# A change to a kernel

A Trainium2 kernel in Tile. Each change is traced through the code before it is run; then its result is given, and at the end why.

## The inputs

From the reference program:

~~~python
D_MODEL = 1024
BATCH = 1
SEQ = 1024
DEPTH = 2
GRID_W = 64
CTX_LEN = 256
NORM_EPS = 1e-6
N_BRANCH = 3
BRANCH_W = D_MODEL // 2
NA_HEAD_DIM = 64
NA_HEADS = BRANCH_W // NA_HEAD_DIM
NA_WIN_ROWS = 8
NA_WIN_COLS = 16
GLA_HEADS = 4
GLA_DV = BRANCH_W // GLA_HEADS
GLA_DK = GLA_DV // 2
GLA_GATE_RANK = 16
GLA_GATE_TAU = 16.0
RET_HEADS = 4
RET_DV = BRANCH_W // RET_HEADS
RET_DK = RET_DV // 2
RET_DECAY_FWD = 5.0
RET_DECAY_BWD = 5.5
CHUNK = 64
ROPE_BASE = 10000.0
IN_SPLITS = (
    NA_HEADS * NA_HEAD_DIM, NA_HEADS * NA_HEAD_DIM, NA_HEADS * NA_HEAD_DIM,
    GLA_HEADS * GLA_DK, GLA_HEADS * GLA_DK, GLA_HEADS * GLA_DV, 2 * GLA_GATE_RANK,
    RET_HEADS * RET_DK, RET_HEADS * RET_DK, RET_HEADS * RET_DV,
    N_BRANCH * BRANCH_W, N_BRANCH * D_MODEL,
)
N_IN = sum(IN_SPLITS)
kernel_name = 'hybrid_na_gla_retention_prefix_dit'
_drawn_inputs = setup_inputs
def setup_inputs(seed: int = 0) -> dict:
    key = jax.random.key(seed)
    ks = jax.random.split(key, 18)
    L, D = DEPTH, D_MODEL
    nrm = lambda k, shape, s: jax.random.normal(k, shape, jnp.float32) * s
    return {
        'x': nrm(ks[0], (BATCH, SEQ, D), 1.0),
        'c': nrm(ks[1], (BATCH, D), 1.0),
        'ctx': nrm(ks[2], (BATCH, CTX_LEN, D), 1.0),
        'c_ctx': nrm(ks[3], (D,), 1.0),
        'w_mod': nrm(ks[4], (L, D, 3 * D), 0.5 * D ** -0.5),
        'b_mod': nrm(ks[5], (L, 3 * D), 0.02),
        'norm_w': 1.0 + nrm(ks[6], (L, D), 0.02),
        'w_in': nrm(ks[7], (L, D, N_IN), D ** -0.5),
        'na_q_norm': 1.0 + nrm(ks[8], (L, NA_HEAD_DIM), 0.02),
        'na_k_norm': 1.0 + nrm(ks[9], (L, NA_HEAD_DIM), 0.02),
        'na_rpb': nrm(ks[10], (L, NA_HEADS, 2 * NA_WIN_ROWS - 1, 2 * NA_WIN_COLS - 1), 0.1),
        'gla_w_gate': nrm(ks[11], (L, 2, GLA_GATE_RANK, GLA_HEADS * GLA_DK), GLA_GATE_RANK ** -0.5),
        'gla_b_gate': nrm(ks[12], (L, 2, GLA_HEADS * GLA_DK), 0.1),
        'gla_out_norm': 1.0 + nrm(ks[13], (L, GLA_HEADS * GLA_DV), 0.02),
        'ret_out_norm': 1.0 + nrm(ks[14], (L, RET_HEADS * RET_DV), 0.02),
        'w_branch': nrm(ks[15], (L, N_BRANCH, BRANCH_W, D), BRANCH_W ** -0.5),
        'w_out': nrm(ks[16], (L, D, D), D ** -0.5),
    }
def setup_inputs(seed=0):
    import zlib
    import numpy as np
    out = dict(_drawn_inputs(seed))
    spreads = {}
    factors = {'norm_w': 6.449,
     'na_q_norm': 8.0,
     'na_k_norm': 8.0,
     'na_rpb': 8.0,
     'gla_b_gate': 8.0,
     'gla_out_norm': 8.0,
     'ret_out_norm': 8.0}
    for name, (base, spread) in spreads.items():
        noise = np.random.default_rng([zlib.crc32(name.encode()), seed]).standard_normal(out[name].shape)
        drawn = base * np.exp(spread * noise) if base else spread * noise
        out[name] = jnp.asarray(drawn.astype(out[name].dtype))
    for name, factor in factors.items():
        out[name] = (out[name] * factor).astype(out[name].dtype)
    return out
~~~

## The kernel

This version passes the check below. Parts that the changes do not touch are left out, as marked.

~~~python
import math
from contextlib import ExitStack
import concourse.bass as bass
import concourse.tile as tile
from concourse import mybir
from concourse._compat import with_exitstack
F32 = mybir.dt.float32
F32R = mybir.dt.float32r
U8 = mybir.dt.uint8
AF = mybir.ActivationFunctionType
ALU = mybir.AluOpType
AX = mybir.AxisListType
PSUM = bass.MemoryType.PSUM
DRAM = bass.MemoryType.DRAM
P = 128
D = 1024
KD = 8
NLAT = 1024
NCTX = 256
NTOK = NLAT + NCTX
LT = NLAT // P
NT = NTOK // P
DEPTH = 2
EPS = 1e-6
BIG = 1.0e30
RET_G = [[math.exp(128.0 * math.log1p(-(2.0 ** -(off + h)))) for h in range(4)] for off in (5.0, 5.5)]
COL0 = (0, 8, 24, 40)
NCOL = (24, 32, 32, 24)
NA_M0, NA_M1 = 0.4, 0.65
BR_ORDER = (2, 1, 0)
def _next_f(c):
    return {8: 9, 9: 0}.get(c, c + 1 if c < 7 else None)
def _next_b(c):
    return None if c == 0 else c - 1
class Drv:
    def __init__(self):
        self.workers, self.lanes = [], []
        self.late, self.later, self.tail = [], [], []
        self.evq, self.evq_next = [], []
        self.gemm = None
        self.loader = None
        self.mult = 1.0
        self.n = 0
    def spawn(self, gen):
        w = {"g": gen, "done": False}
        self.workers.append(w)
        return w
    def lane(self, gen):
        w = {"g": gen, "done": False}
        self.lanes.append(w)
        return w
    def defer(self, fn):
        self.later.append(fn)
    @staticmethod
    def _adv(ws):
        for w in list(ws):
            try:
                next(w["g"])
            except StopIteration:
                w["done"] = True
                ws.remove(w)
    def slot(self, gemm=True):
# ... lines 63 to 81 left out
    def idle(self):
        return not (self.workers or self.late or self.later or self.evq or self.evq_next)
@with_exitstack
def hybrid_kernel(ctx: ExitStack, tc: tile.TileContext, A: dict, out: bass.AP):
    nc = tc.nc
    ctx.enter_context(tc.manual_schedule())
    pe, ve, sc, gp = nc.tensor, nc.vector, nc.scalar, nc.gpsimd
    drv = Drv()
    def dma(dst, src):
        nc.sync.dma_start(dst, src)
    def fv(ap):
        return ap.bitcast(F32)
    pc = ctx.enter_context(tc.tile_pool(name="pc", bufs=1))
    dr = ctx.enter_context(tc.tile_pool(name="dr", bufs=1, space=DRAM))
    pw = ctx.enter_context(tc.tile_pool(name="pw", bufs=4))
    pst = ctx.enter_context(tc.tile_pool(name="pst", bufs=8))
    pu_ = ctx.enter_context(tc.tile_pool(name="pu", bufs=10))
    pg = ctx.enter_context(tc.tile_pool(name="pg", bufs=3, space=PSUM))
    pa = ctx.enter_context(tc.tile_pool(name="pa", bufs=5, space=PSUM))
    def const(name, shape, dt=F32):
        t = pc.tile(list(shape), dt, tag=name, name=name)
        dma(t, A[name])
        return t
    ident = const("ident", [P, P])
    eps_t = pc.tile([P, 1], F32, tag="eps_t", name="eps_t")
    ve.memset(eps_t, EPS)
    mhalf = pc.tile([P, 4], F32, tag="mhalf", name="mhalf")
    ve.memset(mhalf, -0.5)
    def psa(name, shape=(P, 512)):
        return pa.tile(list(shape), F32, tag="a", name=name)
    def psg(name):
        return pg.tile([P, 512], F32, tag="g", name=name)
    def stg(name, dt=F32):
        return pst.tile([P, 512], dt, tag="w2", name=name)
    class Act:
        def __init__(self, name, pools, kd, ntok, dt=F32R, parts=2):
            pools = list(pools)
            self.kd, self.parts, self.ready, self.turn, self.slot = kd, parts, 0, 0, 0
            self.t = {}
            for tb, (t0, n) in enumerate(blocks(ntok)):
                per = 2048 // n
                units = [(x, k) for x in range(parts) for k in range(kd)]
                for i in range(0, len(units), per):
                    pool, tag = pools.pop(0)
                    tl = pool.tile([P, per, n], dt, tag=tag, name=f"{name}{tb}_{i}")
                    for j, u in enumerate(units[i:i + per]):
                        self.t[(tb,) + u] = (tl, j)
        def get(self, x, k, t0, n):
            tl, j = self.t[(t0 // 512, x, k)]
            o = t0 % 512
            return tl[:, j, o:o + n]
        def span(self, x, k0, nk, t0, n):
            tl, j = self.t[(t0 // 512, x, k0)]
            o = t0 % 512
            return tl[:, j:j + nk, o:o + n]
    U = (pu_, "u")
    def blocks(n):
        return [(t0, min(512, n - t0)) for t0 in range(0, n, 512)]
    csi = pc.tile([P, KD, 2], F32, tag="csi", name="csi")
    cfm = pc.tile([P, KD, 2], F32, tag="cfm", name="cfm")
    dma(cfm, A["c_fm"])
    sc.activation(csi, cfm, AF.Tanh, scale=0.5)
    ve.scalar_tensor_tensor(csi, csi, 1.0, cfm, op0=ALU.add, op1=ALU.mult)
    ve.tensor_scalar(csi, csi, 0.5, None, op0=ALU.mult)
    s_fm, sh_fm = [], []
    for l in range(DEPTH):
        s_fm.append(pc.tile([P, KD, 2], F32, tag=f"s_fm{l}", name=f"s_fm{l}"))
        sh_fm.append(pc.tile([P, KD, 2], F32, tag=f"sh_fm{l}", name=f"sh_fm{l}"))
    def mod_mm(pmw, l, c0, nh, ahead, evac):
# ... lines 151 to 153 left out
        for i in range(len(items) + ahead):
            if i < len(items):
                hf, k = items[i]
                wt = pmw.tile([P, 1024], F32, tag="wt", name="wt")
# ... lines 158 to 170 left out
    def mod_ss(l, pm, pmw, ahead=1):
        bm = pm.tile([P, 2, KD], F32, tag="bm", name="bm")
        dma(bm, A["b_mod_fm"][l])
        nw = pm.tile([P, KD], F32, tag="nw", name="nw")
        dma(nw, A["norm_w_fm"][l])
        msb = pm.tile([98, 512], F32, tag="msb", name="msb")
        ve.memset(msb, 0.0)
        def evac(hf, ps):
            for q in range(4):
                ve.tensor_copy(msb[32 * q:32 * q + 2, 256 * hf:256 * hf + 256], ps[32 * q:32 * q + 2, 0:256])
# ... lines 181 to 186 left out
        mm = pm.tile([P, 2, 4, 2, 2], F32, tag="mm", name="mm")
# ... lines 188 to 192 left out
        ve.tensor_scalar(s_fm[l], s_fm[l], 1.0, None, op0=ALU.add)
        ve.tensor_tensor(s_fm[l], s_fm[l], nw.unsqueeze(2).to_broadcast([P, KD, 2]), op=ALU.mult)
        mod_ready[l] = True
    mod_ready = [False, False]
    def mod_gate(l, pmw, gate_sb):
        def evac(hf, ps):
            for q in range(4):
                ve.tensor_copy(gate_sb[32 * q:32 * q + 2, :], ps[32 * q:32 * q + 2, 0:256])
        yield from mod_mm(pmw, l, 2048, 1, 1, evac)
    def norm_tile(mk, layer, t, src, h, pn):
        v = 0 if t < LT else 1
        xt, junk = mk()
# ... lines 205 to 210 left out
        ss = pn.tile([P, 3], F32, tag="ss", name="ss", bufs=4)
        sc.activation(junk, xt, AF.Square, accum_out=ss[:, 0:1])
# ... lines 213 to 247 left out
    class Group:
        def __init__(self, parts, kd):
            self.parts, self.kd = parts, kd
            self.w = sum(n for _, n in parts)
            self.hi, self.lo, self.raw = [], [], []
            self.done = False
        def h(self, k, c0, n):
            return self.hi[k // 4][:, k % 4, c0:c0 + n]
        def l(self, k, c0, n):
            return self.lo[k // 4][:, k % 4, c0:c0 + n]
    halves = []
    def add_group(parts, kd):
        g = Group(parts, kd)
        for k0 in range(0, kd, 4):
            halves.append((g, k0))
        return g
    prog = {"conv": 0, "dma": 0}
    def load_raw():
        n = prog["dma"]
        g, k0 = halves[n]
        raw = pw.tile([P, 4, 272], F32, tag="wraw", name=f"wraw{n}", bufs=2)
        o = 0
        for src, w in g.parts:
            dma(raw[:, :, o:o + w], src.rearrange("(k p) c -> p k c", p=P)[:, k0:k0 + 4, :])
            o += w
        g.raw.append(raw)
        prog["dma"] += 1
    def conv():
# ... lines 276 to 278 left out
        hi = pw.tile([P, 4, 272], F32R, tag="whi", name=f"whi{n}")
        lo = pw.tile([P, 4, 272], F32R, tag="wlo", name=f"wlo{n}")
# ... lines 281 to 288 left out
    def loader():
        wait = 0
        while prog["conv"] < len(halves):
            if prog["dma"] < len(halves) and prog["dma"] < prog["conv"] + 2:
                load_raw()
                wait = 2
            elif wait > 0:
                wait -= 1
            n = prog["conv"]
            if n < prog["dma"] and wait == 0 and (n < 4 or halves[n - 4][0].done):
                conv()
            yield
    def need(g):
        while len(g.hi) < g.kd // 4:
            if prog["dma"] <= prog["conv"]:
                load_raw()
            conv()
    QUANT = 6144
    acc = [0]
    def mms(ps, n, pairs, kd):
        tot = len(pairs) * kd
        i = 0
        for a, b in pairs:
            for k in range(kd):
                pe.matmul(ps, a(k), b(k), start=i == 0, stop=i == tot - 1)
                i += 1
                acc[0] += n
                if acc[0] >= QUANT * drv.mult and i < tot:
                    acc[0] = 0
                    yield
    def end_unit():
        if acc[0] >= QUANT * drv.mult * 0.75:
            acc[0] = 0
            return True
        return False
    def fm_unit(g, m, act, t0, nn, evac):
        ps = psg("fm")
        cs = m * P
        yield from mms(ps[:, :nn], nn,
                       ((lambda k: g.h(k, cs, P), lambda k: act.get(0, k, t0, nn)),
                        (lambda k: g.h(k, cs, P), lambda k: act.get(1, k, t0, nn)),
                        (lambda k: g.l(k, cs, P), lambda k: act.get(0, k, t0, nn))), g.kd)
        drv.evq_next.append(lambda: evac(m, t0, nn, ps[:, :nn]))
        if end_unit():
            yield
    def tm_unit(g, act, t, evac):
        ps = psg("tm")
        w = g.w
        yield from mms(ps[:, :w], w,
                       ((lambda k: act.get(0, k, t * P, P), lambda k: g.h(k, 0, w)),
                        (lambda k: act.get(0, k, t * P, P), lambda k: g.l(k, 0, w)),
                        (lambda k: act.get(1, k, t * P, P), lambda k: g.h(k, 0, w))), g.kd)
        drv.evq_next.append(lambda: evac(t, ps[:, :w]))
        if end_unit():
            yield
    flip = [0]
    def any_copy(dst, src):
        flip[0] ^= 1
        if flip[0]:
            ve.tensor_copy(dst, src)
        else:
            sc.copy(dst, src)
    def lane_join(ws):
        while any(not w["done"] for w in ws):
            yield
    xcur = [A["x"][t * P:(t + 1) * P, :] for t in range(LT)] + [A["ctx"][t * P:(t + 1) * P, :] for t in range(2)]
    L = []
    for layer in range(DEPTH):
        last = layer == DEPTH - 1
        nt_out = LT if last else NT
        w_in = A["w_in"][layer]
        def wcols(c0, n, w_in=w_in):
            return [(w_in[:, c0:c0 + n], n)]
        G = {}
# ... lines 363 to 366 left out
        G["nv"] = [add_group(wcols(1024, 256), KD), add_group(wcols(1280, 256), KD)]
        G["nqk"] = [add_group(wcols(p * P, P) + wcols(512 + p * P, P), KD) for p in range(4)]
        G["g"] = [add_group(wcols(5152 + 256 * i, 256), KD) for i in range(12)]
        G["z"] = {zi: add_group(wcols(3616 + 256 * zi, 256), KD) for zi in (2, 3, 4, 5, 0, 1)}
# ... lines 371 to 374 left out
        def dt_(nm, shape, layer=layer):
            return dr.tile(list(shape), F32, tag=f"{nm}_{layer}", name=f"{nm}_{layer}")
# ... lines 377 to 385 left out
        d["nk"] = dt_("nk", [512, NTOK])
        d["A"] = dt_("A", [NT, P, 512])
        d["done"] = {}
        L.append(d)
    xnew = [dr.tile([P, D], F32, tag=f"xn{t}", name=f"xn{t}") for t in range(NT)]
    def post(pool, ops, gain, o_d, c):
        junk = pool.tile([P, P], F32, tag="pjunk", name="pjunk", bufs=1)
        ss = pool.tile([P, 12], F32, tag="pss", name="pss", bufs=2)
        on = pool.tile([P, 4, P], F32, tag="pon", name="pon", bufs=1)
        osb = stg("posb")
        def squares():
            sc.copy(osb, ops)
            for h in range(4):
                sc.activation(junk, ops[:, h * P:(h + 1) * P], AF.Square, accum_out=ss[:, h:h + 1])
            gp.tensor_scalar(ss[:, 4:8], ss[:, 0:4], 1.0 / P, EPS, op0=ALU.mult, op1=ALU.add)
            gp.tensor_tensor(ss[:, 8:12], ss[:, 4:8], mhalf, op=ALU.pow)
        drv.tail.append(squares)
        yield
        yield
        ve.tensor_tensor(on, osb.rearrange("p (h d) -> p h d", h=4), ss[:, 8:12].unsqueeze(2).to_broadcast([P, 4, P]), op=ALU.mult)
        yield
        pt = psa("post_t", (P, 4, P))
        for h in range(4):
            pe.transpose(pt[:, h, :], on[:, h, :], ident)
        yield
        of = stg("pof")
        ve.tensor_tensor(of.rearrange("p (h t) -> p h t", h=4), pt, gain.unsqueeze(2).to_broadcast([P, 4, P]), op=ALU.mult)
        drv.defer(lambda: dma(o_d.rearrange("(h d) t -> d h t", d=P)[:, :, c * P:(c + 1) * P], of.rearrange("p (h t) -> p h t", h=4)))
    def load_gain(pool, key, layer):
        g = pool.tile([P, 4], F32, tag="gain", name="gain", bufs=1)
        dma(g, A[key][layer])
        ve.tensor_scalar(g, g, 0.25, None, op0=ALU.mult)
        return g
    def state_step(S, lohi, c, n, scal):
        for h in range(4):
            hs = slice(h * P, (h + 1) * P)
            ve.scalar_tensor_tensor(S[lohi, n, hs], S[lohi, c, hs], scal(h), S[lohi, n, hs], op0=ALU.mult, op1=ALU.add)
    LO, HI = slice(0, 64), slice(64, 128)
    def put_state(S, pu, c):
        if _next_f(c) is not None:
            sc.copy(S[LO, _next_f(c), :], pu[LO, :])
        if _next_b(c) is not None:
            sc.copy(S[HI, _next_b(c), :], pu[HI, :])
    def retention(layer):
        d = L[layer]
        with tc.tile_pool(name=f"ret{layer}", bufs=2) as pr, tc.tile_pool(name=f"retc{layer}", bufs=1) as prc:
            def rc(name, shape):
                t = prc.tile(list(shape), F32, tag=name, name=name)
                dma(t, A[name])
                return t
# ... lines 436 to 441 left out
            S = prc.tile([P, NT, 512], F32, tag="S", name="S")
            ve.memset(S[LO, 8, :], 0.0)
            ve.memset(S[HI, 9, :], 0.0)
            def rope(dst, src, c, nh, tmp):
                w = nh * 64
                ve.tensor_tensor(dst.rearrange("p (h d) -> p h d", h=nh), src.rearrange("p (h d) -> p h d", h=nh),
                                 r_cos[:, c, :].unsqueeze(1).to_broadcast([P, nh, 64]), op=ALU.mult)
                s4 = src.rearrange("p (h a x i) -> p h a x i", h=nh, a=2, x=2)
                t4 = tmp[:, :w].rearrange("p (h a x i) -> p h a x i", h=nh, a=2, x=2)
                sn = r_sin[:, c, :].rearrange("p (a x i) -> p a x i", a=2, x=2)
                for x in range(2):
                    ve.tensor_tensor(t4[:, :, :, x, :], s4[:, :, :, 1 - x, :],
                                     sn[:, :, x, :].unsqueeze(1).to_broadcast([P, nh, 2, 16]), op=ALU.mult)
                ve.tensor_tensor(dst, dst, tmp[:, :w], op=ALU.add)
            def phase1(c):
                kv = pr.tile([P, 256], F32, tag="kv", name="kv", bufs=2)
# ... lines 458 to 461 left out
                v = pr.tile([P, 512], F32, tag="v", name="v1", bufs=3)
                dma(v, d["ret"][c * P:(c + 1) * P, 512:1024])
                if c < LT:
                    krt = pr.tile([P, 256], F32, tag="kr", name="kr", bufs=1)
                    tmp = pr.tile([P, 512], F32, tag="rt", name="rt", bufs=1)
                    rope(krt, kv, c, 4, tmp)
                    kr = krt
                k2 = pr.tile([P, 8, 64], F32, tag="k2", name="k2", bufs=2)
# ... lines 470 to 492 left out
            def phase2(c):
                qk0 = pr.tile([P, 512], F32, tag="qk0", name="qk0", bufs=2)
                dma(qk0, d["ret"][c * P:(c + 1) * P, 0:512])
                yield
                yield
                qk = qk0
                if c < LT:
                    qk = pr.tile([P, 512], F32, tag="qk", name="qk", bufs=1)
                    tmp = pr.tile([P, 512], F32, tag="rt", name="rt2", bufs=1)
                    rope(qk, qk0, c, 8, tmp)
                v = pr.tile([P, 512], F32, tag="v", name="v", bufs=3)
                dma(v, d["ret"][c * P:(c + 1) * P, 512:1024])
                yield
                p1 = psa("ret_t1", (P, 4, P))
                for j in range(4):
                    pe.transpose(p1[:, j, :], qk[:, j * P:(j + 1) * P], ident)
                yield
                qkT = pr.tile([P, 4, P], F32, tag="qkT", name="qkT", bufs=1)
                sc.copy(qkT, p1)
                q2T = pr.tile([P, 2, 2, P], F32, tag="q2T", name="q2T", bufs=2)
                for x in range(2):
                    xs = slice(64 * x, 64 * x + 64)
                    for dd_ in range(2):
                        ve.tensor_tensor(q2T[64 * dd_:64 * dd_ + 64, :, x, :], p1[xs, 0:2, :], r_qt[xs, :, dd_, :], op=ALU.mult)
                yield
                pats = [psa("ret_att") for _ in range(2)]
                for i in range(2):
                    for x in range(2):
                        hp = slice(x * 64, x * 64 + 64)
                        pe.matmul(pats[x][:, i * P:(i + 1) * P], qkT[hp, 2 + i, :], qkT[hp, i, :], start=True, stop=True)
                yield
                att = pr.tile([P, 2, 2, P], F32, tag="att", name="att", bufs=1)
                for x in range(2):
                    ve.tensor_tensor(att[:, :, x, :], pats[x][:, 0:256].rearrange("p (i t) -> p i t", i=2),
                                     r_dec.rearrange("p (i x) t -> p i x t", x=2)[:, :, x, :], op=ALU.mult)
                yield
                po = psa("ret_o")
                for h in range(4):
                    hs = slice(h * P, (h + 1) * P)
                    pe.matmul(po[:, hs], att[:, h // 2, h % 2, :], v[:, hs], start=True, stop=False)
                    pe.matmul(po[:, hs], q2T[:, h // 2, h % 2, :], S[:, c, hs], start=False, stop=True)
                yield
                yield from post(pr, po, gain, d["o"][2], c)
            drv.mult = 1.5
            ws = []
            for c in range(d["nt"]):
                ws.append(drv.spawn(phase2(c)))
                yield
            yield from lane_join(ws)
            drv.mult = 1.0
    def gla(layer):
        d = L[layer]
        with tc.tile_pool(name=f"gla{layer}", bufs=2) as pl, tc.tile_pool(name=f"glac{layer}", bufs=1) as plc:
            def lcst(name, shape, dt=F32, src=None):
                t = plc.tile(list(shape), dt, tag=name, name=name)
                dma(t, A[name] if src is None else src)
                return t
            tri = lcst("g_tri", [P, 2, P])
            gmask = plc.tile([P, 6, P], U8, tag="gmask", name="gmask")
            for i in range(2):
                gmf = pl.tile([P, 3, P], F32, tag="eq", name="gmf", bufs=2)
# ... lines 554 to 556 left out
            wgt = plc.tile([98, 512], F32R, tag="wgt", name="wgt")
            wgr, wgh = stg("wgr"), stg("wgh", F32R)
            dma(wgr[0:98], A["gla_wg"][layer])
            ve.tensor_copy(wgh[0:98], wgr[0:98])
            ve.tensor_tensor(wgr[0:98], wgr[0:98], fv(wgh[0:98]), op=ALU.subtract)
            ve.tensor_scalar(wgt, fv(wgh[0:98]), gcol[0:98, 6:7], None, op0=ALU.mult)
            ve.scalar_tensor_tensor(wgt, wgr[0:98], gcol[0:98, 7:8], fv(wgt), op0=ALU.mult, op1=ALU.add)
            gain = load_gain(plc, "gla_gain", layer)
            s_pm, s_mp = gcol[:, 2:3], gcol[:, 3:4]
# ... lines 566 to 568 left out
            S = plc.tile([P, NT, 512], F32, tag="S", name="Sg")
            ve.memset(S[LO, 8, :], 0.0)
            ve.memset(S[HI, 9, :], 0.0)
            dec = plc.tile([P, NT, 4], F32, tag="dec", name="dec")
            gTs = []
            for i in range(2):
                gT = plc.tile([98, P], F32R, tag=f"gT{i}", name=f"gT{i}")
                ve.tensor_copy(gT[96:98, :], gcol[96:98, 10:11].to_broadcast([2, P]))
                gTs.append(gT)
            def load_dup(dst, src, c):
                s = src.rearrange("(h d) t -> d h t", d=64)[:, :, c * P:(c + 1) * P]
                dma(dst[LO], s)
                dma(dst[HI], s)
            def phase1(c, i):
                g32 = pl.tile([P, 32], F32, tag="g32", name="g32", bufs=2)
# ... lines 584 to 598 left out
                e1 = pl.tile([P, 512], F32, tag="eq", name="e1", bufs=2)
                la = pl.tile([P, 512], F32, tag="ek", name="la", bufs=2)
# ... lines 601 to 604 left out
                kd_ = pl.tile([P, 4, P], F32, tag="kd", name="kd", bufs=2)
                load_dup(kd_, d["gk"], c)
                yield
                yield
                ve.tensor_tensor(la, la, e1, op=ALU.subtract)
                yield
                pcu = psa("gla_cum", (P, 4, P))
                for h in range(4):
                    for dd_ in range(2):
                        pe.matmul(pcu[64 * dd_:64 * dd_ + 64, h, :], la[:, h * P + 64 * dd_:h * P + 64 * dd_ + 64],
                                  tri[:, dd_, :], start=True, stop=True)
                yield
                Ac = pl.tile([P, 4, P], F32, tag="Ac", name="Ac1", bufs=2)
                sc.copy(Ac, pcu)
                drv.defer(lambda: dma(d["A"][c], Ac.rearrange("p h t -> p (h t)")))
                lst = pl.tile([P, 4], F32, tag="lst", name="lst", bufs=2)
                ve.tensor_copy(lst[LO, :], Ac[LO, :, P - 1])
                ve.tensor_copy(lst[HI, :], Ac[HI, :, 0])
                dd = pl.tile([P, 4, P], F32, tag="dd", name="dd_u", bufs=3)
                ve.tensor_tensor(dd, Ac, lst.unsqueeze(2).to_broadcast([P, 4, P]), op=ALU.subtract)
                sc.activation(dec[:, c, :], lst, AF.Exp, scale=s_pm)
                sc.activation(dd, dd, AF.Exp, scale=s_mp)
                vt = pl.tile([P, 512], F32, tag="v", name="vt1", bufs=2)
# ... lines 628 to 635 left out
                for h in range(4):
                    pe.transpose(ptk[:, h, :], dd[:, h, :], ident)
                yield
                kt = pl.tile([P, 4, P], F32, tag="att", name="kt", bufs=2)
# ... lines 640 to 642 left out
                for h in range(4):
                    hs = slice(h * P, (h + 1) * P)
                    pe.matmul(pu[:, hs], kt[:, h, :], vt[:, hs], start=True, stop=True)
                yield
                put_state(S, pu, c)
                if c != 8 and _next_f(c) is not None:
                    state_step(S, LO, c, _next_f(c), lambda h: dec[LO, c, h:h + 1])
            sc.preload_act_table_set("natural_log_exp_and_others")
            ws = []
            for i, c in enumerate([8, 9] + list(range(8))):
                ws.append(drv.spawn(phase1(c, i)))
                yield
                yield
            yield from lane_join(ws)
            for c in range(8, 0, -1):
                state_step(S, HI, c, _next_b(c), lambda h: dec[HI, c, h:h + 1])
                if c % 2:
                    yield
            LV = (6, 0, 1, 2, 3, 4, 5)
            drv.mult = 1.0
            def phase2(c):
                Ac = pl.tile([P, 4, P], F32, tag="Ac", name="Ac2", bufs=2)
                dma(Ac.rearrange("p h t -> p (h t)"), d["A"][c])
                kd_ = pl.tile([P, 4, P], F32, tag="kd", name="kd2", bufs=2)
                load_dup(kd_, d["gk"], c)
                qd = pl.tile([P, 4, P], F32, tag="qd", name="qd", bufs=2)
# ... lines 669 to 671 left out
                ash = pl.tile([P, 4, P], F32, tag="ash", name="ash", bufs=1)
                ve.tensor_copy(ash[LO, :, 1:P], Ac[LO, :, 0:P - 1])
                ve.tensor_copy(ash[HI, :, 1:P], Ac[HI, :, 1:P])
                att = pl.tile([P, 4, P], F32, tag="att", name="att", bufs=2)
                def view(t, L2):
                    return t.rearrange("p h t -> p (h t)").rearrange("p (b l) -> p b l", l=L2)
                def mk_dd(lv):
                    Lh = 64 >> lv
                    dd = pl.tile([P, 4, P], F32, tag="dd", name="dd", bufs=3)
                    nb = 512 // (2 * Lh)
                    av, dv = view(Ac, 2 * Lh), view(dd, 2 * Lh)
                    rv = view(ash, 2 * Lh)[:, :, Lh:Lh + 1].to_broadcast([P, nb, Lh])
                    gp.tensor_tensor(dv[:, :, Lh:], av[:, :, Lh:], rv, op=ALU.subtract)
                    gp.tensor_tensor(dv[:, :, :Lh], rv, av[:, :, :Lh], op=ALU.subtract)
                    return dd
                dds = [mk_dd(lv) for lv in LV[:2]]
                yield
                vt = None
                for i, lv in enumerate(LV):
# ... lines 691 to 695 left out
                    E_ = dds[i]
                    sc.activation(E_, E_, AF.Exp)
                    ev = view(E_, 2 * Lh)
                    eq_ = pl.tile([P, 4, P], F32, tag="eq", name="eq", bufs=2)
                    ek_ = pl.tile([P, 4, P], F32, tag="ek", name="ek", bufs=2)
                    eq, qv = view(eq_, 2 * Lh), view(qd, 2 * Lh)
                    rsc, lsc = (m12, m21) if lv == 6 else (m10, m01)
                    if lv == 6:
                        ve.tensor_tensor(view(ek_, 2), view(kd_, 2), km.unsqueeze(1).to_broadcast([P, nb, 2]), op=ALU.mult)
                    else:
                        ve.tensor_tensor(ek_, E_, kd_, op=ALU.mult)
                    ve.scalar_tensor_tensor(eq[:, :, Lh:], ev[:, :, Lh:], rsc, qv[:, :, Lh:], op0=ALU.mult, op1=ALU.mult)
                    ve.scalar_tensor_tensor(eq[:, :, :Lh], ev[:, :, :Lh], lsc, qv[:, :, :Lh], op0=ALU.mult, op1=ALU.mult)
                    if i == 5:
                        vt = pl.tile([P, 512], F32, tag="v", name="vt", bufs=2)
                        dma(vt, d["gla"][c * P:(c + 1) * P, 0:512])
                    if i == 6:
                        qi = pl.tile([P, 4, P], F32, tag="qi", name="qi", bufs=1)
# ... lines 714 to 717 left out
                    for h in range(4):
                        pe.matmul(pl_[:, h, :], ek_[:, h, :], eq_[:, h, :], start=True, stop=True)
                    drv_evac = (lv, pl_)
                    def merge(lv=lv, pl_=pl_):
                        if lv == 6:
                            sc.copy(att, pl_)
                        else:
                            ve.copy_predicated(att, gmask[:, lv, :].unsqueeze(1).to_broadcast([P, 4, P]), pl_)
                    if i + 1 < len(LV):
                        drv.evq.append(merge)
                    else:
                        yield
                        merge()
                yield
                po = psa("gla_o")
                for h in range(4):
                    hs = slice(h * P, (h + 1) * P)
                    pe.matmul(po[:, hs], att[:, h, :], vt[:, hs], start=True, stop=False)
                    pe.matmul(po[:, hs], qi[:, h, :], S[:, c, hs], start=False, stop=True)
                yield
                yield from post(pl, po, gain, d["o"][1], c)
            ws = []
            for c in range(d["nt"]):
                ws.append(drv.spawn(phase2(c)))
                for _ in range(8):
                    yield
            yield from lane_join(ws)
            drv.mult = 1.0
    def na(layer):
        d = L[layer]
        ntok, last = d["ntok"], d["last"]
        with tc.tile_pool(name=f"na{layer}", bufs=2) as pn:
            ws = []
            vts = {}
            def load_v(p):
                vw = pn.tile([P, 16, P], F32, tag="vw", name="vw", bufs=2)
                vcx = pn.tile([P, 2, P], F32, tag="vcx", name="vcx", bufs=2)
                vts[p] = vw, vcx
                nv = d["nv"][:, p * P:(p + 1) * P]
                for j in range(4):
                    dma(vw[0:4 * NCOL[j], j * 4:j * 4 + 4, :],
                        nv[0:NLAT, :].rearrange("(g c r) d -> (c r) g d", g=4, r=4)[4 * COL0[j]:4 * COL0[j] + 4 * NCOL[j], :, :])
                    yield
                dma(vcx, nv[NLAT:NTOK, :].rearrange("(c p) d -> p c d", p=P))
            def heads(p):
                drv.mult = NA_M0
                vw, vcx = vts[p]
                def split(hd, t0, nn):
                    hs = slice(64 * hd, 64 * hd + 64)
                    os = slice(64 - 64 * hd, 128 - 64 * hd)
                    pieces = []
                    for src, dst, on in ((d["nk"], ks[hd], True), (d["nq"], qs[hd], t0 < ntok)):
                        if on:
                            st = stg("nsp")
                            dma(st[:, :nn], src[p * P + 64 * hd:p * P + 64 * hd + 64, t0:t0 + nn].unsqueeze(0).to_broadcast([2, 64, nn]))
                            pieces.append((st, dst[:, t0:t0 + nn]))
                    yield
                    yield
                    for st, dst in pieces:
                        sc.copy(dst, st[:, :nn])
                    yield
                    yield
                    ve.tensor_tensor(kl[hs, t0:t0 + nn], pieces[0][0][hs, :nn], fv(pieces[0][1][hs]), op=ALU.subtract)
                    for st, dst in pieces[1:]:
                        ve.tensor_tensor(dst[os], st[os, :nn], fv(dst[os]), op=ALU.subtract)
                qs = [pn.tile([P, ntok], F32R, tag=f"q{x}", name=f"q{x}", bufs=1) for x in range(2)]
                ks = [pn.tile([P, NTOK], F32R, tag=f"k{x}", name=f"k{x}", bufs=1) for x in range(2)]
                kl = pn.tile([P, NTOK], F32R, tag="kl", name="kl", bufs=1)
# ... lines 786 to 796 left out
                    def prod(outs, kof):
                        for hd in range(2):
                            pe.matmul(outs[hd], qs[hd][:, qc:qc + P], kof(ks[hd][:]), start=True, stop=False)
                        for hd in range(2):
                            hs = slice(hd * 64, hd * 64 + 64)
                            pe.matmul(outs[hd], qs[hd][hs, qc:qc + P], kof(kl[hs]), start=False, stop=True)
# ... lines 803 to 809 left out
                def soft1(pss, win, bias):
                    psc, psw = pss
                    P_ = pn.tile([P, 640], F32, tag="P_", name="P_", bufs=4)
                    st = pn.tile([P, 8], F32, tag="nst", name="nst", bufs=4)
# ... lines 814 to 826 left out
                def soft2(ps_, win):
                    P_, st = ps_
                    nw = 0 if win is None else 12 * NCOL[win[1]]
                    if win is not None:
                        ve.tensor_tensor(st[:, 5:6], st[:, 3:4], st[:, 4:5], op=ALU.add)
                    ve.reciprocal(st[:, 6:7], st[:, 5:6])
                    ve.tensor_scalar(P_[:, 0:nw + 256], P_[:, 0:nw + 256], st[:, 6:7], 0.25, op0=ALU.mult, op1=ALU.mult)
                def transp(P_, win):
                    ptw, nw = None, 0
                    if win is not None:
                        cw = 4 * NCOL[win[1]]
                        nw = 3 * cw
                        ptw = psa("na_ptw")
                        for i in range(3):
                            pe.transpose(ptw[0:cw, i * P:(i + 1) * P], P_[:, i * cw:(i + 1) * cw], ident)
                    ptc = psa("na_ptc")
                    for i in range(2):
                        pe.transpose(ptc[:, i * P:(i + 1) * P], P_[:, nw + i * P:nw + (i + 1) * P], ident)
                    return ptw, ptc
                def evac_t(hd, pts, win):
                    hs = slice(hd * 64, hd * 64 + 64)
                    ptw, ptc = pts
                    PT = pn.tile([P, 640], F32, tag="PT", name="PT", bufs=3)
# ... lines 850 to 860 left out
                def pair(qc, win, dst, after):
                    bts = [None, None]
                    if win is not None:
                        half, j = win
                        nw = 12 * NCOL[j]
                        bt = pn.tile([P, 2, 384], F32, tag="bt", name="bt", bufs=2)
# ... lines 867 to 902 left out
                            def after(oN=oN, half=half, p=p):
                                dma(d["o"][0][p * P:(p + 1) * P, 512 * half:512 * half + 512], oN)
# ... lines 905 to 914 left out
                            def after(oN=oN, p=p):
                                dma(d["o"][0][p * P:(p + 1) * P, NLAT:NTOK], oN[:, 0:256])
# ... lines 917 to 924 left out
        drv.mult = 1.0
    def spill_tm(dst, c0, w):
        def f(t, ps):
            st = stg("st_tm")
            any_copy(st[:, :w], ps)
            drv.defer(lambda: dma(dst[t * P:(t + 1) * P, c0:c0 + w], st[:, :w]))
        return f
    def spill_nv(dst, c0):
        lat = dst[0:NLAT, :].rearrange("(g c r) d -> g r c d", g=4, r=4)
        def f(t, ps):
            st = stg("st_nv")
            any_copy(st[:, :256], ps)
            if t < LT:
                to = lat[t // 2, 2 * (t % 2):2 * (t % 2) + 2, :, c0:c0 + 256]
            else:
                to = dst[t * P:(t + 1) * P, c0:c0 + 256]
            drv.defer(lambda: dma(to, st[:, :256]))
        return f
    def spill_fm(dst, scale):
        def f(m, t0, nn, ps):
            st = stg("st_fm")
            sc.activation(st[:, :nn], ps, AF.Copy, scale=scale)
            drv.defer(lambda: dma(dst[m * P:(m + 1) * P, t0:t0 + nn], st[:, :nn]))
        return f
    blks = []
    def projections(layer):
# ... lines 951 to 955 left out
        def tm(g, n, evac):
            need(g)
            for t in range(n):
                while h.ready <= t:
                    yield
                yield from tm_unit(g, h, t, evac)
            g.done = True
        def tm2(ga, gb, n, ea, eb):
            need(ga)
# ... lines 965 to 968 left out
            for x, i in order:
                while h.ready < min(i + (2 if i else 1), n):
                    yield
                if x:
                    need(gb)
                yield from tm_unit((ga, gb)[x], h, i, (ea, eb)[x])
                if (x, i) == (0, n - 1):
                    ga.done = True
            gb.done = True
        def fm(g, ns, evac):
            need(g)
            for m in range(g.w // P):
                for t0, nn in blocks(ns[m]):
                    yield from fm_unit(g, m, h, t0, nn, evac)
            g.done = True
        yield from tm2(G["ret"][0], G["ret"][1], NT, spill_tm(d["ret"], 256, 256), spill_tm(d["ret"], 512, 256))
        yield from tm(G["ret"][2], NT, spill_tm(d["ret"], 768, 256))
        yield from tm(G["ret"][3], nt, spill_tm(d["ret"], 0, 256))
        d["done"]["ret"] = True
        yield from fm(G["gla"][0], [NTOK] * 2, spill_fm(d["gk"], 1.0))
        yield from tm(G["gla"][1], NT, spill_tm(d["gla"], 0, 272))
        yield from tm(G["gla"][2], NT, spill_tm(d["gla"], 272, 272))
        yield from fm(G["gla"][3], [ntok] * 2, spill_fm(d["gq"], 0.125))
        d["done"]["gla"] = True
        for i in range(2):
            yield from tm(G["nv"][i], NT, spill_nv(d["nv"], 256 * i))
        if layer == 0:
            blks.append(const("blk_mean", [P, P]))
        blk = blks[0]
        qkw = pc.tile([P, 2], F32, tag=f"qkw{layer}", name=f"qkw{layer}")
        dma(qkw, A["na_qkw"][layer])
        ve.tensor_scalar(qkw[:, 0:1], qkw[:, 0:1], -0.0625, None, op0=ALU.mult)
        ve.tensor_scalar(qkw[:, 1:2], qkw[:, 1:2], -0.5, None, op0=ALU.mult)
        def qk_evac(p):
            def f(m, t0, nn, ps):
                raw, sq, rs = stg("nraw"), stg("nsq"), stg("nrs")
                sc.copy(raw[:, :nn], ps)
                sc.activation(sq[:, :nn], raw[:, :nn], AF.Square)
                def w():
                    yield
                    pm_ = psa("na_ms")
                    pe.matmul(pm_[:, :nn], blk, sq[:, :nn], start=True, stop=True)
                    yield
                    sc.activation(rs[:, :nn], pm_[:, :nn], AF.Ln, bias=eps_t)
                    sc.activation(rs[:, :nn], rs[:, :nn], AF.Exp, scale=-0.5)
                    sc.activation(sq[:, :nn], rs[:, :nn], AF.Square)
                    yield
                    yield
                    ve.scalar_tensor_tensor(rs[:, :nn], raw[:, :nn], qkw[:, m:m + 1], rs[:, :nn], op0=ALU.mult, op1=ALU.mult)
                    ve.scalar_tensor_tensor(sq[:, :nn], pm_[:, :nn], eps_t, sq[:, :nn], op0=ALU.add, op1=ALU.mult)
                    if m == 0 and t0 < NLAT:
                        o_, i_, s_ = (u[:, :nn] for u in (raw, rs, sq))
                        for j in range(4):
                            ve.scalar_tensor_tensor(o_.rearrange("p (j r c) -> p j r c", j=4, c=16)[:, j],
                                                    s_.rearrange("p (r j c) -> p j r c", j=4, c=16)[:, j], -3.0,
                                                    i_.rearrange("p (r j c) -> p j r c", j=4, c=16)[:, j], op0=ALU.add, op1=ALU.mult)
                    elif t0 < NLAT:
                        o_, i_, s_ = (u[:, :nn] for u in (raw, rs, sq))
                        for j in range(2):
                            ve.scalar_tensor_tensor(o_.rearrange("p (g c r) -> p g r c", g=2, r=4)[:, j],
                                                    s_.rearrange("p (g r c) -> p g r c", g=2, r=4)[:, j], -3.0,
                                                    i_.rearrange("p (g r c) -> p g r c", g=2, r=4)[:, j], op0=ALU.add, op1=ALU.mult)
                    else:
                        ve.scalar_tensor_tensor(raw[:, :nn], sq[:, :nn], -3.0, rs[:, :nn], op0=ALU.add, op1=ALU.mult)
                    dst = d["nq"] if m == 0 else d["nk"]
                    drv.defer(lambda: dma(dst[p * P:(p + 1) * P, t0:t0 + nn], raw[:, :nn]))
                drv.spawn(w())
            return f
        for p in range(4):
            yield from fm(G["nqk"][p], [ntok, NTOK], qk_evac(p))
        yield
        yield
        d["done"]["nqk"] = True
        def g_evac(gi):
            def f(m, t0, nn, ps):
                st = stg("st_g")
                sc.activation(st[:, :nn], ps, AF.Tanh, scale=0.5)
                r = gi * 256 + m * P
                drv.defer(lambda: dma(d["g"][r // D, r % D:r % D + P, t0:t0 + nn], st[:, :nn]))
            return f
        for gi in range(12):
            yield from fm(G["g"][gi], [ntok] * 2, g_evac(gi))
        def z_evac(zi):
            def f(m, t0, nn, ps):
                r = zi * 256 + m * P
                br, ro = r // 512, r % 512
                ot = stg("ot")
                dma(ot[:, :nn], d["o"][br][ro:ro + P, t0:t0 + nn])
                st = stg("st_z")
                sc.activation(st[:, :nn], ps, AF.Tanh, scale=0.5)
                ve.scalar_tensor_tensor(st[:, :nn], st[:, :nn], 1.0, ps, op0=ALU.add, op1=ALU.mult)
                def w():
                    yield
                    yield
                    if br == 2:
                        bt = d["bact"][2]
                        ve.tensor_tensor(st[:, :nn], st[:, :nn], ot[:, :nn], op=ALU.mult)
                        hi, lo = bt.get(0, ro // P, t0, nn), bt.get(1, ro // P, t0, nn)
                        sc.copy(hi, st[:, :nn])
                        gp.tensor_tensor(lo, st[:, :nn], fv(hi), op=ALU.subtract)
                    else:
                        gp.tensor_tensor(st[:, :nn], st[:, :nn], ot[:, :nn], op=ALU.mult)
                        drv.defer(lambda: dma(d["b"][br][ro:ro + P, t0:t0 + nn], st[:, :nn]))
# ... lines 1072 to 1126 left out
                    def w():
                        yield
                        yield
                        sc.copy(hi, gt[:, :nn])
                        yield
                        yield
                        ve.tensor_tensor(lo, gt[:, :nn], fv(hi), op=ALU.subtract)
# ... lines 1134 to 1154 left out
        for t0, nn in blocks(ntok):
# ... lines 1156 to 1163 left out
            def pre(t):
                xt = stg("xo")
                dma(xt[:, :256], d["x"][t][:, 256 * gi:256 * gi + 256])
                return xt
            def f(t, ps, xt):
                st = stg("st_o")
                ve.tensor_tensor(st[:, :256], ps, gbc[0 if t < LT else 1][:, 256 * gi:256 * gi + 256], op=ALU.mult)
                gp.tensor_tensor(st[:, :256], st[:, :256], xt[:, :256], op=ALU.add)
                dst = out[t * P:(t + 1) * P, :] if last else xnew[t]
                def store():
                    dma(dst[:, 256 * gi:256 * gi + 256], st[:, :256])
                    if gi == 3 and not last:
                        d["xready"].append(t)
                drv.defer(store)
# ... lines 1178 to 1187 left out
    def attention_lane(layer):
# ... lines 1189 to 1198 left out
        ep = es.enter_context(tc.tile_pool(name=f"E{layer}", bufs=5))
        pgb = es.enter_context(tc.tile_pool(name=f"gb{layer}", bufs=1))
        E = (ep, "e")
        d["bact"] = {2: Act(f"br{layer}", [E] * 5, 4, d["ntok"])}
        d["E"] = E
        gate_sb = pgb.tile([98, 256], F32, tag="gate_sb", name="gate_sb")
        d["gbc"] = [pgb.tile([P, D], F32, tag=f"gb{v}", name=f"gb{v}") for v in range(1 if d["last"] else 2)]
        with tc.tile_pool(name=f"modw{layer}", bufs=2) as pmw, tc.tile_pool(name=f"modp{layer}", bufs=1) as pm:
            yield from lane_join([drv.spawn(mod_gate(layer, pmw, gate_sb))])
            for v, gb in enumerate(d["gbc"]):
                sel = pm.tile([98, P], F32, tag=f"sel{v}", name=f"sel{v}")
# ... lines 1210 to 1213 left out
                    def w(gb=gb, sel=sel, q=q, ob=ob):
                        yield
                        pgt = [psa("gate_ps") for _ in range(2)]
                        for x in range(2):
                            q2 = slice(64 * q + 32 * x, 64 * q + 32 * x + 2)
                            pe.matmul(pgt[x][:, 0:256], sel[q2, :], gate_sb[q2, :], start=True, stop=True)
                        yield
                        for x in range(2):
                            c = 512 * q + 256 * x
                            ve.tensor_tensor(gb[:, c:c + 256], pgt[x][:, 0:256], ob[:, 256 * x:256 * x + 256], op=ALU.add)
# ... lines 1224 to 1228 left out
    def start_lane():
        with tc.tile_pool(name="st0", bufs=1) as ps0, tc.tile_pool(name="st0w", bufs=6) as ps0w:
            h = Act("h0", [U] * 10, KD, NTOK)
            def mk():
                return (ps0.tile([P, D], F32, tag="xt", name="xt", bufs=6), ps0.tile([P, D], F32, tag="junk", name="junk"))
# ... lines 1234 to 1252 left out
    def next_norm():
# ... lines 1254 to 1257 left out
        with tc.tile_pool(name="nrm1", bufs=1) as pn1:
            ws = []
            def mk():
                tl = ep.tile([P, 2, D], F32, tag=tag, name="nt1")
                return tl[:, 0], tl[:, 1]
# ... lines 1263 to 1272 left out
    def stream():
        for layer in range(DEPTH):
            yield from projections(layer)
            while not L[layer].get("mod_done"):
                yield
            yield
            yield
            if not L[layer]["last"]:
                drv.lane(next_norm())
            yield from merge(layer)
    drv.gemm = stream()
# ... lines 1284 to 1287 left out
def _tables():
    import numpy as np
    f8 = np.float64
    T = {}
# ... lines 1292 to 1382 left out
def _layout(inp):
    import numpy as np
    a = {k: np.asarray(v) for k, v in inp.items()}
    L = {}
# ... lines 1387 to 1402 left out
    L = {k: np.ascontiguousarray(v) for k, v in L.items()}
    L.update(_tables())
    return L
def kernel(**inputs):
# ... lines 1407 to 1410 left out
    for name, arr in _layout(inputs).items():
        arrays[f"in_{name}"] = arr
        aps[name] = nc.dram_tensor(f"in_{name}", arr.shape, mybir.dt.from_np(arr.dtype), kind="ExternalInput").ap()
    o = nc.dram_tensor("out_0", (NLAT, D), F32, kind="ExternalOutput").ap()
# ... lines 1415 to 1419 left out
~~~

## The check

Each version is built for the chip and then run in the instruction-level simulator with its race detector on. The run must end, and the outputs must be finite and agree with the reference within bounds. A version can fail by a data race, a semaphore race, a deadlock, NaN or inf, wrong values, a read of memory that it has not written, or a refusal by the build. The simulator fills memory that was never written with NaN and refuses most reads of bytes that still belong to an earlier tile. Tile gives a tile its slot at its first write; tiles of one tag take their slots in the order in which the code first writes them, while other ready work may be reordered; a deadlock over slots is found when the kernel is built.

## Change 1, to the kernel above

~~~diff
--- before.py
+++ after.py
@@ -26,6 +26,8 @@
 RET_G = [[math.exp(128.0 * math.log1p(-(2.0 ** -(off + h)))) for h in range(4)] for off in (5.0, 5.5)]
 COL0 = (0, 8, 24, 40)
 NCOL = (24, 32, 32, 24)
+RT_M = 1.5
+GL_M = (1.0, 1.0, 1.0)
 NA_M0, NA_M1 = 0.4, 0.65
 BR_ORDER = (2, 1, 0)
 def _next_f(c):
@@ -94,7 +96,7 @@
     pc = ctx.enter_context(tc.tile_pool(name="pc", bufs=1))
     dr = ctx.enter_context(tc.tile_pool(name="dr", bufs=1, space=DRAM))
     pw = ctx.enter_context(tc.tile_pool(name="pw", bufs=4))
-    pst = ctx.enter_context(tc.tile_pool(name="pst", bufs=8))
+    pst = ctx.enter_context(tc.tile_pool(name="pst", bufs=9))
     pu_ = ctx.enter_context(tc.tile_pool(name="pu", bufs=10))
     pg = ctx.enter_context(tc.tile_pool(name="pg", bufs=3, space=PSUM))
     pa = ctx.enter_context(tc.tile_pool(name="pa", bufs=5, space=PSUM))
@@ -533,7 +535,7 @@
                     pe.matmul(po[:, hs], q2T[:, h // 2, h % 2, :], S[:, c, hs], start=False, stop=True)
                 yield
                 yield from post(pr, po, gain, d["o"][2], c)
-            drv.mult = 1.5
+            drv.mult = RT_M
             ws = []
             for c in range(d["nt"]):
                 ws.append(drv.spawn(phase2(c)))
@@ -647,6 +649,7 @@
                 put_state(S, pu, c)
                 if c != 8 and _next_f(c) is not None:
                     state_step(S, LO, c, _next_f(c), lambda h: dec[LO, c, h:h + 1])
+            drv.mult = GL_M[0]
             sc.preload_act_table_set("natural_log_exp_and_others")
             ws = []
             for i, c in enumerate([8, 9] + list(range(8))):
@@ -659,7 +662,6 @@
                 if c % 2:
                     yield
             LV = (6, 0, 1, 2, 3, 4, 5)
-            drv.mult = 1.0
             def phase2(c):
                 Ac = pl.tile([P, 4, P], F32, tag="Ac", name="Ac2", bufs=2)
                 dma(Ac.rearrange("p h t -> p (h t)"), d["A"][c])
@@ -740,6 +742,7 @@
             for c in range(d["nt"]):
                 ws.append(drv.spawn(phase2(c)))
                 for _ in range(8):
+                    drv.mult = GL_M[2] if d["done"].get("nqk") else GL_M[1]
                     yield
             yield from lane_join(ws)
             drv.mult = 1.0
@@ -993,7 +996,11 @@
         for i in range(2):
             yield from tm(G["nv"][i], NT, spill_nv(d["nv"], 256 * i))
         if layer == 0:
-            blks.append(const("blk_mean", [P, P]))
+            blkf = stg("blk")
+            dma(blkf[:, :P], A["blk_mean"])
+            blkr = pc.tile([P, P], F32R, tag="blk_mean", name="blk_mean")
+            ve.tensor_copy(blkr, blkf[:, :P])
+            blks.append(blkr)
         blk = blks[0]
         qkw = pc.tile([P, 2], F32, tag=f"qkw{layer}", name=f"qkw{layer}")
         dma(qkw, A["na_qkw"][layer])
@@ -1004,10 +1011,16 @@
                 raw, sq, rs = stg("nraw"), stg("nsq"), stg("nrs")
                 sc.copy(raw[:, :nn], ps)
                 sc.activation(sq[:, :nn], raw[:, :nn], AF.Square)
+                parts = [stg(f"nsq{x}", F32R)[:, :nn] for x in range(2)]
+                sc.copy(parts[0], sq[:, :nn])
+                gp.tensor_tensor(parts[1], sq[:, :nn], fv(parts[0]), op=ALU.subtract)
                 def w():
                     yield
+                    yield
+                    yield
                     pm_ = psa("na_ms")
-                    pe.matmul(pm_[:, :nn], blk, sq[:, :nn], start=True, stop=True)
+                    for x in range(2):
+                        pe.matmul(pm_[:, :nn], blk, parts[x], start=x == 0, stop=x == 1)
                     yield
                     sc.activation(rs[:, :nn], pm_[:, :nn], AF.Ln, bias=eps_t)
                     sc.activation(rs[:, :nn], rs[:, :nn], AF.Exp, scale=-0.5)
~~~

### Trace

1. The hunks, in order.
   - `RT_M = 1.5` and `GL_M = (1.0, 1.0, 1.0)` are new constants.
   - `pst` goes from 8 to 9 buffers of [P, 512] F32, tag `w2`.
   - `drv.mult = RT_M` replaces 1.5.
   - `drv.mult = GL_M[0]` comes before GLA phase 1. The `drv.mult = 1.0` before phase 2 goes, and a choice on `d["done"].get("nqk")` enters the phase 2 spawn loop.
   - `blk_mean` is loaded into a `w2` tile and copied to an F32R tile in `pc`.
   - `qk_evac` gets two F32R `w2` tiles, a ScalarE copy, a GpSimd subtract, two more yields and two accumulating matmuls into `pm_`.

2. Pacing. `RT_M` equals the old 1.5, so retention is unchanged. Retention ends with `drv.mult = 1.0`, and `GL_M[0]` is 1.0, so the removed assignment has nothing to restore. `d["done"] = {}` exists from layer setup, so `.get("nqk")` yields None or True, and both choices give 1.0. No data or wait hangs on these lines. This closes.

3. Space. Growth is 2048 bytes per partition.
   - Always open: `wraw` 2 x 4352 = 8704, `whi` and `wlo` 8 x 4352 = 34816, `pu` 10 x 8192 = 81920, `pst` now 9 x 2048 = 18432. That is 143872.
   - `pc`: about 1.5 KiB of printed constants, and `blk_mean` stays at 512 bytes.
   - GLA: about 67500 in printed tiles, of which `S` is 20480.
   - `na`: `q`, `k` and `kl` 25600, `vw` 16384, `vcx` 2048, `P_` 10240, `PT` 7680, `bt` 6144, `nst` 128. That is 68224 before `oN`.

   With one 2048-byte `oN`, the old kernel already stands near 143872 - 2048 + 1536 + 70272 = 213632. The Trainium skill (SBUF) gives roughly 208 KiB usable, 212992. The old kernel builds, so either that approximate reserve is not the builder's exact limit or a hidden line changes the sum. The new figure, 215680, is below the 229376 active bytes. The exact total cannot be formed. The printed lines show no refusal, but some doubt remains.

4. The constant. `blkf = stg("blk")` is written in columns 0:128 by `dma(blkf[:, :P], A["blk_mean"])`, and `ve.tensor_copy(blkr, blkf[:, :P])` reads exactly those columns. `blkr` is fully written before any `qk_evac` matmul is emitted. Layer 1 takes `blks[0]` again, and `pc` stays open. Could rounding to F32R harm it? `_tables` is left out. A mean over 64 entries would be 1/64, a power of two, and would survive. Even a rounded scale would shift the mean only slightly. The staging tile is released after the copy, which depends on nothing later.

5. Operand types. `sc.copy(parts[0], sq[:, :nn])` writes F32R. `gp.tensor_tensor(parts[1], sq[:, :nn], fv(parts[0]), ...)` reads two SBUF operands and writes SBUF, so GpSimd touches no PSUM. The z path uses the same form for `lo`. Both matmul operands are now F32R: `blk` [128,128] against [128,nn], with nn 512 or 256. The output is at most 512 fp32, one bank. `fv(parts[0])` bitcasts a slice, as `fv(hi)` does. Legal by the printed lines.

6. Numbers. `sq` = hi + lo, where hi is the rounded copy and lo the remainder. The product is blk*hi + blk*lo. Flags for x=0 are `start=True, stop=False`, and for x=1 `start=False, stop=True`. No other matmul of the group intervenes, because both come from one uninterrupted loop, and `pm_` owns its bank. The second therefore adds to the first over the same columns. The split loses at most the rounding of lo. After that, `sc.activation(sq[:, :nn], rs..., AF.Square)` overwrites `sq`. Both readers of the old `sq` (copy, subtract) were emitted before it, and Tile's WAR tracking holds the overwrite back.

7. Does the longer delay break the handover of `nq` and `nk`? The worker takes 3 + 1 + 2 yields before its deferred store, while `d["done"]["nqk"] = True` follows two yields after the last unit. The last units belong to p = 3. `split` for p = 0 reads rows 0..127, whose units ended six blocks or so per p earlier, many slots back. Rows 384..511 are read only in `heads(3)`, after three full head pairs. In `na`, `load_v` also yields first. The old worker needed four yields against the same flag, so the flag alone never guaranteed p = 3 and distance carries it. The gap grew by two yields only. The start condition in `attention_lane` is left out. For p = 0 the printed distance suffices.

8. Slots of `w2`, the main question: can the first writes jam? One 512-wide unit is 24 matmuls, 12288 columns. At mult 1.0 it yields at 6144 and again in `end_unit`, two slots. A 256-wide unit takes one slot.
   - Unit 1, slot s: raw1, sq1, p0_1, p1_1, four live.
   - Slot s+2: the four of unit 2, eight live.
   - Three yields on: the matmuls read p0_1 and p1_1.
   - One yield later: rs1 is first written. Even without p0_1 and p1_1 freed it is the ninth, and it fits.
   - Slot s+4 brings the four of a 512-wide unit 3, slot s+3 those of a 256-wide one. Live with a 256-wide unit 3 are raw1, sq1, rs1, four of unit 2 and four of unit 3, eleven against nine. Some first write must hold until earlier tiles drain.

9. Is that hold a cycle? If p0_3 on ScalarE holds, it needs p0_2/p1_2 read by PE or raw1/sq1/rs1 retired. The PE matmuls of unit 2 need p0_2 and p1_2, whose ScalarE and GpSimd writes were issued two slots earlier, plus a `pa` bank. The DVE tail of unit 1 needs rs1, whose ScalarE writes come four yields after its evacuation. If those writes stand ahead of the held copy, the tail is independent of unit 3. A block could form if rs1 stood behind the held copy, or if GLA instructions from the same slots stood ahead of the tail on DVE and needed later ScalarE results.

   `slot` is left out, so the order of workers against evacuations is not shown. Other engines may go on past a held first write, though under `tc.manual_schedule()` nothing written behind it on its own engine can. That lets the unit 2 matmuls and the unit 1 tail proceed, and they free slots without needing any of unit 3. rs1 precedes rs2, and each unit's tail needs at most its own five tiles, within nine. The suspicion remains only as an order risk and is not certain on the printed lines.

10. PSUM. `pm_` is first written later but is held for the same span, from matmul to the `scalar_tensor_tensor` on it. At one unit per two slots and about three yields of life, at most two are live among five `pa` banks, as before. DVE and ScalarE reads of it are ordered by Tile. This closes.

11. Weighing. The pacing, the constant, operand legality, accumulation flags and the DRAM handover all hold. The riskiest new access is the first write of `parts` and `rs` under nine `w2` slots. What closes it is that `for x in range(2): pe.matmul(pm_..., parts[x], ...)` frees two tiles before `rs` is needed, and the tail depends on nothing from a later unit. A slot deadlock is the leading fault if one exists, and a space refusal comes second. The forecast is a pass.

Verdict before the run: it passes the check (chance of passing: 66 in 100).

### Result

The version was refused by the build.

~~~text
ValueError: Not enough space for pool "glac0" with 25 kb per partition, max_allocated=0 in MemoryType.SB. There was 24.90625 kb per partition left
  Pool allocated at kernel.py:547
  line 1429, in kernel: hybrid_kernel(tc, aps, o)
~~~

## Trying a fix

Step 3 left this refusal open. Pool `glac0` asks 25 kb and 24.90625 kb is left: 96 bytes short. The ninth `w2` buffer in `pst` takes 2048 bytes, so with `bufs=8` there would be 1952 to spare. A repair must return them without the jam of step 8.

~~~diff
--- before.py
+++ after.py
@@ -97,5 +97,5 @@
     dr = ctx.enter_context(tc.tile_pool(name="dr", bufs=1, space=DRAM))
     pw = ctx.enter_context(tc.tile_pool(name="pw", bufs=4))
-    pst = ctx.enter_context(tc.tile_pool(name="pst", bufs=9))
+    pst = ctx.enter_context(tc.tile_pool(name="pst", bufs=8))
     pu_ = ctx.enter_context(tc.tile_pool(name="pu", bufs=10))
     pg = ctx.enter_context(tc.tile_pool(name="pg", bufs=3, space=PSUM))
@@ -1009,5 +1009,5 @@
         def qk_evac(p):
             def f(m, t0, nn, ps):
-                raw, sq, rs = stg("nraw"), stg("nsq"), stg("nrs")
+                raw, sq = stg("nraw"), stg("nsq")
                 sc.copy(raw[:, :nn], ps)
                 sc.activation(sq[:, :nn], raw[:, :nn], AF.Square)
@@ -1023,13 +1023,13 @@
                         pe.matmul(pm_[:, :nn], blk, parts[x], start=x == 0, stop=x == 1)
                     yield
-                    sc.activation(rs[:, :nn], pm_[:, :nn], AF.Ln, bias=eps_t)
-                    sc.activation(rs[:, :nn], rs[:, :nn], AF.Exp, scale=-0.5)
-                    sc.activation(sq[:, :nn], rs[:, :nn], AF.Square)
-                    yield
-                    yield
-                    ve.scalar_tensor_tensor(rs[:, :nn], raw[:, :nn], qkw[:, m:m + 1], rs[:, :nn], op0=ALU.mult, op1=ALU.mult)
-                    ve.scalar_tensor_tensor(sq[:, :nn], pm_[:, :nn], eps_t, sq[:, :nn], op0=ALU.add, op1=ALU.mult)
+                    sc.activation(sq[:, :nn], pm_[:, :nn], AF.Ln, bias=eps_t)
+                    sc.activation(sq[:, :nn], sq[:, :nn], AF.Exp, scale=-0.5)
+                    yield
+                    yield
+                    ve.scalar_tensor_tensor(raw[:, :nn], raw[:, :nn], qkw[:, m:m + 1], sq[:, :nn], op0=ALU.mult, op1=ALU.mult)
+                    ve.scalar_tensor_tensor(pm_[:, :nn], pm_[:, :nn], eps_t, sq[:, :nn], op0=ALU.add, op1=ALU.mult)
+                    ve.tensor_tensor(pm_[:, :nn], pm_[:, :nn], sq[:, :nn], op=ALU.mult)
                     if m == 0 and t0 < NLAT:
-                        o_, i_, s_ = (u[:, :nn] for u in (raw, rs, sq))
+                        o_, i_, s_ = (u[:, :nn] for u in (sq, raw, pm_))
                         for j in range(4):
                             ve.scalar_tensor_tensor(o_.rearrange("p (j r c) -> p j r c", j=4, c=16)[:, j],
@@ -1037,5 +1037,5 @@
                                                     i_.rearrange("p (r j c) -> p j r c", j=4, c=16)[:, j], op0=ALU.add, op1=ALU.mult)
                     elif t0 < NLAT:
-                        o_, i_, s_ = (u[:, :nn] for u in (raw, rs, sq))
+                        o_, i_, s_ = (u[:, :nn] for u in (sq, raw, pm_))
                         for j in range(2):
                             ve.scalar_tensor_tensor(o_.rearrange("p (g c r) -> p g r c", g=2, r=4)[:, j],
@@ -1043,7 +1043,7 @@
                                                     i_.rearrange("p (g r c) -> p g r c", g=2, r=4)[:, j], op0=ALU.add, op1=ALU.mult)
                     else:
-                        ve.scalar_tensor_tensor(raw[:, :nn], sq[:, :nn], -3.0, rs[:, :nn], op0=ALU.add, op1=ALU.mult)
+                        ve.scalar_tensor_tensor(sq[:, :nn], pm_[:, :nn], -3.0, raw[:, :nn], op0=ALU.add, op1=ALU.mult)
                     dst = d["nq"] if m == 0 else d["nk"]
-                    drv.defer(lambda: dma(dst[p * P:(p + 1) * P, t0:t0 + nn], raw[:, :nn]))
+                    drv.defer(lambda: dma(dst[p * P:(p + 1) * P, t0:t0 + nn], sq[:, :nn]))
                 drv.spawn(w())
             return f
~~~

Eight buffers give GLA 26.90625 kb for its 25 kb, and later pools their old space. Dropping `rs` leaves four `w2` tiles a unit, all first written at evacuation, so a tail waits for no further slot. `pm_` carries the correction in PSUM with one PSUM input per instruction. The algebra is unchanged apart from rounding. Remaining risks are a `w2` hold under GLA and `pm_` living slightly longer among five `pa` banks. A pass is likely. Chance of passing: 77 in 100.

The patched version deadlocked.

~~~text
DeadlockException: Deadlock detected!
Tile nsq0_5463 (needed by I-5465, InstTensorCopy from kernel.py::1015) is waiting for a slot of tag 'w2' of pool 'pst' (bufs=8); all of that tag's slots are held by nraw_5324, nraw_5416, nraw_5459, nsq0_5420, nsq1_5421, nsq_5325, nsq_5417, nsq_5460.
If the tiles on a line above must be live at the same time, raise bufs= for their tag or give some of them another tag.
  line 1428, in kernel: with tile.TileContext(nc) as tc:
~~~

### A second try, on top of the first

The first fault, the space refusal of `glac0`, is gone; the patch fell short on the slot order that step 8 suspected. `nsq0_5463`, a unit's first part, finds all eight `w2` slots held: `nraw` and `nsq` of the oldest unit, four tiles of the next, and the new unit's `nraw` and `nsq`. The middle unit's matmuls, which would free `nsq0_5420` and `nsq1_5421`, wait three yields, and the oldest unit's result leaves six yields after evacuation instead of four. Nothing frees a slot before the blocked copy. A repair must shorten both lives: square in the unit's own PSUM bank, so that only `raw` and two parts are staged, drop the two added yields, and take `sq` only after the matmuls. GpSimd cannot read PSUM, so VectorE subtracts.

~~~diff
--- before.py
+++ after.py
@@ -1009,13 +1009,11 @@
         def qk_evac(p):
             def f(m, t0, nn, ps):
-                raw, sq = stg("nraw"), stg("nsq")
+                raw = stg("nraw")
                 sc.copy(raw[:, :nn], ps)
-                sc.activation(sq[:, :nn], raw[:, :nn], AF.Square)
+                sc.activation(ps, raw[:, :nn], AF.Square)
                 parts = [stg(f"nsq{x}", F32R)[:, :nn] for x in range(2)]
-                sc.copy(parts[0], sq[:, :nn])
-                gp.tensor_tensor(parts[1], sq[:, :nn], fv(parts[0]), op=ALU.subtract)
+                sc.copy(parts[0], ps)
+                ve.tensor_tensor(parts[1], ps, fv(parts[0]), op=ALU.subtract)
                 def w():
-                    yield
-                    yield
                     yield
                     pm_ = psa("na_ms")
@@ -1023,4 +1021,5 @@
                         pe.matmul(pm_[:, :nn], blk, parts[x], start=x == 0, stop=x == 1)
                     yield
+                    sq = stg("nsq")
                     sc.activation(sq[:, :nn], pm_[:, :nn], AF.Ln, bias=eps_t)
                     sc.activation(sq[:, :nn], sq[:, :nn], AF.Exp, scale=-0.5)
~~~

A unit holds three `w2` tiles until its matmuls one yield later, then `raw`, then `raw` and `sq`, and its result leaves after four yields. The original held two, then three, over the same four yields, so total pressure should not exceed that of the passing kernel. Space stays at eight buffers. Risks are the third early first write where units follow closely, and the `pg` bank held until VectorE subtracts. A pass is the likelier outcome. Chance of passing: 77 in 100.

The patched version passed the check.

The last run confirms that the build places every pool, that no slot deadlock is left and that the values agree; the patched version was not run on a chip. The patch cures the faults and keeps the F32R split. It gives up the ninth buffer, both added yields and the subtract on GpSimd, which moves to VectorE. No run tested shorter lives alone, without the correction carried in `pm_`. The body of `slot` is left out, so the tries count yields and cannot show the order of workers and evacuations within one slot; that part rests on the runs.

## Why change 1 failed

Every open pool must fit in what is left of the partition; that rule comes from the first message. Before the change, eight `w2` slots left room for `glac0`; the ninth took it. Saving only the missing bytes inside GLA's two pools would not be enough on the printed sums: with nine slots, `na0` reaches 143872 + 1536 + 68224 = 213632 bytes, 640 above the Trainium skill's approximate 208 KiB (SBUF page). This was not run alone.

The second rule concerns slots; the first try's run shows it, while change 1 itself was refused for space. The first writes of a tag come in the order of the code, so a first write may wait only for releases that can happen without it. The old kernel staged two tiles per unit at evacuation, and its matmul read `sq` one yield later. The change staged four and delayed the matmuls by two more yields. Space and slots therefore pull against each other: the return to `bufs=8` settles the first, and fewer, shorter-lived tiles settle the second.

On a chip. The build refuses this version, so no program exists and nothing reaches a chip.

The trace in hindsight. Step 3 went wrong. It summed `na` and wrote "The old kernel builds, so either that approximate reserve is not the builder's exact limit or a hidden line changes the sum". The overshoot came from its own guess of one extra 2048-byte `oN` in the pool. No printed line allocates `oN` there. Without it the old `na` total is 211584, which fits.

It then compared 215680 with 229376 active bytes, leaving out the 16 KiB descriptor scratch that the Trainium skill's size table subtracts. It also had 67500 for GLA and never added it to 143872 and `pc`. That sum lands within about 100 bytes of 212992 and should have forced an exact count.

Step 8 found the right crowding. Step 9 then argued it away with "That lets the unit 2 matmuls and the unit 1 tail proceed", and step 11 took that as closed. The first try's run contradicts the argument for eight slots: it jammed on a part's first write, even with `rs` gone. With nine slots the build stopped at space, so that case was not run. The patched version keeps the two parts and passes with eight.

To carry over. When a change makes a pool larger, add up in bytes the pools that are open with it in each phase, against the usable size after the DMA scratch (about 208 KiB), not the active 224 KiB. If the sum says the passing kernel does not fit, recheck the guessed tiles before doubting the limit. When a change stages more tiles of one tag, holds them longer or takes slots away, recount the tiles alive at each first write. Where they exceed the slots, check that the releases which the write waits for can come without it, rather than trust that other work will run ahead.
